# Low-half key operand of the attention scores moved to resident zero-padded tiles, so that the score correction matmul contracts over all 128 partitions

A Trainium2 kernel in Tile, reviewed for correctness before it was run.

## The reference

~~~python
import math
import jax, jax.numpy as jnp
from jax import lax
import numpy as np
D_MODEL = 1024
BATCH = 1
SEQ = 512
DEPTH = 2
DIFF_HEADS = 4
DIFF_HEAD_DIM = 64
DIFF_WIDTH = DIFF_HEADS * 2 * DIFF_HEAD_DIM
SB_HEADS = 8
SB_HEAD_DIM = 64
SB_WIDTH = SB_HEADS * SB_HEAD_DIM
IN_COLS = 3 * DIFF_WIDTH + 3 * SB_WIDTH + 2 * D_MODEL
FFN_HIDDEN = -(-(8 * D_MODEL) // (3 * 256)) * 256
Q_BLOCK = 128
ROPE_THETA = 10000.0
NORM_EPS = 1e-6
kernel_name = "hybrid_diffattn_stickbreaking_gated"
def rms_norm(x, g):
    xf = x.astype(jnp.float32)
    y = xf * lax.rsqrt(jnp.mean(xf * xf, axis=-1, keepdims=True) + NORM_EPS)
    return (y * g.astype(jnp.float32)).astype(x.dtype)
def rope_tables(seq, dim):
    pos = jnp.arange(seq, dtype=jnp.float32)
    inv = ROPE_THETA ** (-jnp.arange(0, dim, 2, dtype=jnp.float32) / dim)
    ang = pos[:, None] * inv[None, :]
    return jnp.cos(ang), jnp.sin(ang)
def apply_rope(t, cos, sin):
    c = cos[None, :, None, :].astype(t.dtype)
    s = sin[None, :, None, :].astype(t.dtype)
    t1, t2 = jnp.split(t, 2, axis=-1)
    return jnp.concatenate([t1 * c - t2 * s, t2 * c + t1 * s], axis=-1)
def to_blocks(t):
    b, h, s, d = t.shape
    return t.reshape(b, h, s // Q_BLOCK, Q_BLOCK, d).transpose(2, 0, 1, 3, 4)
def from_blocks(o):
    nb, b, h, q, dv = o.shape
    return o.transpose(1, 0, 3, 2, 4).reshape(b, nb * q, h, dv)
def diff_attention(q1, q2, k1, k2, v, lam):
    s_len = k1.shape[2]
    kpos = jnp.arange(s_len)
    qpos_blocks = kpos.reshape(-1, Q_BLOCK)
    scale = DIFF_HEAD_DIM ** -0.5
    def block(args):
        qb1, qb2, qpos = args
        mask = kpos[None, :] <= qpos[:, None]
        def probs(qb, k):
            sc = jnp.einsum('bhqd,bhkd->bhqk', qb, k).astype(jnp.float32) * scale
            sc = jnp.where(mask, sc, -jnp.inf)
            return jax.nn.softmax(sc, axis=-1)
        w = probs(qb1, k1) - lam * probs(qb2, k2)
        return jnp.einsum('bhqk,bhkd->bhqd', w.astype(v.dtype), v)
    o = lax.map(block, (to_blocks(q1), to_blocks(q2), qpos_blocks))
    return from_blocks(o)
def stick_breaking_attention(q, k, v):
    s_len = k.shape[2]
    kpos = jnp.arange(s_len)
    qpos_blocks = kpos.reshape(-1, Q_BLOCK)
    scale = SB_HEAD_DIM ** -0.5
    def block(args):
        qb, qpos = args
        mask = kpos[None, :] < qpos[:, None]
        z = jnp.einsum('bhqd,bhkd->bhqk', qb, k).astype(jnp.float32) * scale
        log_beta = jax.nn.log_sigmoid(z)
        log_rem = jnp.where(mask, jax.nn.log_sigmoid(-z), 0.0)
        key_axis = log_rem.ndim - 1
        after = lax.cumsum(log_rem, axis=key_axis, reverse=True) - log_rem
        a = jnp.where(mask, jnp.exp(log_beta + after), 0.0)
        return jnp.einsum('bhqk,bhkd->bhqd', a.astype(v.dtype), v)
    o = lax.map(block, (to_blocks(q), qpos_blocks))
    return from_blocks(o)
def hybrid_layer(x, cos, sin, layer, g_attn, w_in, b_gate, lam_p, subln, w_o_diff, w_o_sb,
                 w_out, g_ffn, w_ffn_in, w_ffn_out):
    b, s, _ = x.shape
    h = rms_norm(x, g_attn)
    proj = h @ w_in
    offs = np.cumsum([DIFF_WIDTH, DIFF_WIDTH, DIFF_WIDTH, SB_WIDTH, SB_WIDTH, SB_WIDTH]).tolist()
    dq, dk, dv, sq, sk, sv, gates = jnp.split(proj, offs, axis=-1)
    dq = apply_rope(dq.reshape(b, s, 2 * DIFF_HEADS, DIFF_HEAD_DIM), cos, sin)
    dk = apply_rope(dk.reshape(b, s, 2 * DIFF_HEADS, DIFF_HEAD_DIM), cos, sin)
    dq = dq.reshape(b, s, DIFF_HEADS, 2, DIFF_HEAD_DIM).transpose(3, 0, 2, 1, 4)
    dk = dk.reshape(b, s, DIFF_HEADS, 2, DIFF_HEAD_DIM).transpose(3, 0, 2, 1, 4)
    dv = dv.reshape(b, s, DIFF_HEADS, 2 * DIFF_HEAD_DIM).transpose(0, 2, 1, 3)
    lam_init = 0.8 - 0.6 * math.exp(-0.3 * layer)
    lp = lam_p.astype(jnp.float32)
    lam = jnp.exp(jnp.sum(lp[0] * lp[1])) - jnp.exp(jnp.sum(lp[2] * lp[3])) + lam_init
    o_diff = diff_attention(dq[0], dq[1], dk[0], dk[1], dv, lam)
    o_diff = (rms_norm(o_diff, subln) * (1.0 - lam_init)).reshape(b, s, DIFF_WIDTH)
    sq = sq.reshape(b, s, SB_HEADS, SB_HEAD_DIM).transpose(0, 2, 1, 3)
    sk = sk.reshape(b, s, SB_HEADS, SB_HEAD_DIM).transpose(0, 2, 1, 3)
    sv = sv.reshape(b, s, SB_HEADS, SB_HEAD_DIM).transpose(0, 2, 1, 3)
    o_sb = stick_breaking_attention(sq, sk, sv).reshape(b, s, SB_WIDTH)
    g_diff, g_sb = jnp.split(jax.nn.sigmoid(gates + b_gate), 2, axis=-1)
    merged = g_diff * (o_diff @ w_o_diff) + g_sb * (o_sb @ w_o_sb)
    x = x + merged @ w_out
    h2 = rms_norm(x, g_ffn)
    gate, up = jnp.split(h2 @ w_ffn_in, 2, axis=-1)
    return x + (jax.nn.silu(gate) * up) @ w_ffn_out
def setup_inputs(seed: int = 0) -> dict:
    key = jax.random.key(seed)
    ks = jax.random.split(key, 14)
    f32 = jnp.float32
    nrm = lambda k, shape, scale: jax.random.normal(k, shape, f32) * scale
    return {
        "x": nrm(ks[0], (BATCH, SEQ, D_MODEL), 1.0),
        "norm_attn": 1.0 + nrm(ks[1], (DEPTH, D_MODEL), 0.02),
        "w_in": nrm(ks[2], (DEPTH, D_MODEL, IN_COLS), D_MODEL ** -0.5),
        "b_gate": nrm(ks[3], (DEPTH, 2 * D_MODEL), 0.02),
        "diff_lambda": nrm(ks[4], (DEPTH, 4, DIFF_HEAD_DIM), 0.1),
        "diff_subln": 1.0 + nrm(ks[5], (DEPTH, 2 * DIFF_HEAD_DIM), 0.02),
        "w_o_diff": nrm(ks[6], (DEPTH, DIFF_WIDTH, D_MODEL), DIFF_WIDTH ** -0.5),
        "w_o_sb": nrm(ks[7], (DEPTH, SB_WIDTH, D_MODEL), SB_WIDTH ** -0.5),
        "w_out": nrm(ks[8], (DEPTH, D_MODEL, D_MODEL), D_MODEL ** -0.5),
        "norm_ffn": 1.0 + nrm(ks[9], (DEPTH, D_MODEL), 0.02),
        "w_ffn_in": nrm(ks[10], (DEPTH, D_MODEL, 2 * FFN_HIDDEN), D_MODEL ** -0.5),
        "w_ffn_out": nrm(ks[11], (DEPTH, FFN_HIDDEN, D_MODEL), FFN_HIDDEN ** -0.5),
        "norm_final": 1.0 + nrm(ks[12], (D_MODEL,), 0.02),
    }
def reference(x, norm_attn, w_in, b_gate, diff_lambda, diff_subln, w_o_diff, w_o_sb, w_out,
              norm_ffn, w_ffn_in, w_ffn_out, norm_final):
    cos, sin = rope_tables(x.shape[1], DIFF_HEAD_DIM)
    for layer in range(DEPTH):
        x = hybrid_layer(x, cos, sin, layer, norm_attn[layer], w_in[layer], b_gate[layer],
                         diff_lambda[layer], diff_subln[layer], w_o_diff[layer], w_o_sb[layer],
                         w_out[layer], norm_ffn[layer], w_ffn_in[layer], w_ffn_out[layer])
    return rms_norm(x, norm_final)
_drawn_inputs = setup_inputs
def setup_inputs(seed=0):
    import zlib
    import numpy as np
    out = dict(_drawn_inputs(seed))
    spreads = {}
    factors = {'b_gate': 8.0, 'diff_subln': 4.787, 'norm_ffn': 2.958, 'norm_final': 2.889}
    for name, (base, spread) in spreads.items():
        noise = np.random.default_rng([zlib.crc32(name.encode()), seed]).standard_normal(out[name].shape)
        drawn = base * np.exp(spread * noise) if base else spread * noise
        out[name] = __import__('jax').numpy.asarray(drawn.astype(out[name].dtype))
    for name, factor in factors.items():
        out[name] = (out[name] * factor).astype(out[name].dtype)
    return out
~~~

## The kernel before

This version passed the check below.

~~~python
import math
from contextlib import ExitStack
import concourse.bass as bass
from concourse import mybir
from concourse._compat import with_exitstack
from concourse.masks import make_identity
F32 = mybir.dt.float32
F32R = mybir.dt.float32r
BF16 = mybir.dt.bfloat16
AF = mybir.ActivationFunctionType
ALU = mybir.AluOpType
AX = mybir.AxisListType
P = 128
DEPTH = 2
S = 512
D = 1024
KT = D // P
HID = 2816
NH = HID // P
EPS = 1e-6
NEG = -1.0e30
SEG = {0: (0, 0, 0, 128), 2: (0, 128, 128, 384), 3: (1, 0, 512, 512), 1: (2, 0, 1024, 256)}
BANKS = ((0, 512), (512, 512), (1024, 256))
TSEG = {0: (0, 0, 0), 1: (1, 0, 512), 3: (1, 384, 896), 2: (2, 0, 1024)}
C_NA, C_NF, C_NL, C_BG, C_SL, C_LP = 0, 16, 32, 40, 72, 74
BUFS = dict(mx=4, sm=4, blk=12, tmp=5, stk=8, v=3, wk=4, wT=3)
BANK_BUFS = dict(mm=3, at=5)
W_BUFS, W_AHEAD = 4, 2
GATES_IN_BLK = 4
FILL = (3, 3, 3, 3, 4, 4, 4, 4)
LAG = 2
def f32(ap):
    return ap.bitcast(F32)
@with_exitstack
def trunk(ctx: ExitStack, tc, xT, par, tab, scn, msk, w_in, w_o, w_out, w_fi, w_fo, out):
    nc = tc.nc
    cst = ctx.enter_context(tc.tile_pool(name="cst", bufs=1))
    wp = ctx.enter_context(tc.tile_pool(name="wp", bufs=3))
    hp = ctx.enter_context(tc.tile_pool(name="hp", bufs=8))
    rp = ctx.enter_context(tc.tile_pool(name="rp", bufs=2))
    psm = ctx.enter_context(tc.tile_pool(name="psm", bufs=3, space=bass.MemoryType.PSUM))
    def bank(tag, name):
        return psm.tile([P, 512], F32, name=name, tag=tag, bufs=BANK_BUFS[tag])
    UNITS = [("s", i) for i in range(4)] + [("d", i) for i in range(4)]
    def unit_groups(u):
        kind, i = u
        return [("in", c + i) for c in ((4, 0, 8) if kind == "d" else (16, 12, 20))]
    GATES = []
    for m in range(8):
        GATES += [("in", 24 + 8 + m), ("in", 24 + m)]
    layer_order = list(unit_groups(UNITS[0]))
    slots = []
    gi = 0
    for n in range(8):
        g = unit_groups(UNITS[n + 1]) if n < 7 else []
        while len(g) < FILL[n] and gi < len(GATES):
            g.append(GATES[gi])
            gi += 1
        slots.append(g)
        layer_order += g
    TAIL0 = GATES[gi:]
    layer_order += TAIL0
    layer_order += [("o", m) for m in range(8)] + [("out", m) for m in range(8)]
    layer_order += [("fi", j) for j in range(2 * NH)]
    layer_order += [("fo", m, c) for m in range(8) for c in range(3)]
    stream = [(l,) + k for l in range(DEPTH) for k in layer_order]
    def w_src(k):
        l, kind, i = k[:3]
        if kind == "fo":
            c0, c1 = k[3] * 1024, min(k[3] * 1024 + 1024, HID)
            return w_fo[l, i][:, c0:c1]
        return {"in": w_in, "o": w_o, "out": w_out, "fi": w_fi}[kind][l, i]
    ready = []
    state = {"next": 0}
    def w_pieces(*steps):
        n = state["next"]
        state["next"] = n + 1
        src = w_src(stream[n])
        cols = src.shape[1]
        raw = wp.tile([P, 1024], F32, name=f"wr{n}", tag="wr", bufs=2)
        hi = wp.tile([P, 1024], F32R, name=f"wh{n}", tag="wh", bufs=W_BUFS)
        lo = wp.tile([P, 1024], F32R, name=f"wl{n}", tag="wl", bufs=W_BUFS)
        ready.append((stream[n], hi, lo))
        at = 0
        for n_cols in steps:
            c = slice(at, min(at + n_cols, cols))
            at = c.stop
            nc.sync.dma_start(out=raw[:, c], in_=src[:, c])
            nc.scalar.copy(out=hi[:, c], in_=raw[:, c])
            eng = nc.gpsimd if stream[n][1] == "in" and n % 4 == 0 else nc.vector
            eng.tensor_tensor(out=lo[:, c], in0=raw[:, c], in1=f32(hi[:, c]), op=ALU.subtract)
            yield
    def w_prefetch():
        for _ in w_pieces(1024):
            pass
    def w_get(*key):
        while len(ready) <= W_AHEAD and state["next"] < len(stream):
            w_prefetch()
        k, hi, lo = ready.pop(0)
        assert k == key, (k, key)
        return hi, lo
    pt = cst.tile([P, C_LP], F32, name="pt")
    nc.scalar.dma_start(out=pt, in_=par[:, :C_LP])
    ident = cst.tile([P, P], F32, name="ident")
    make_identity(nc, ident)
    ones_d = cst.tile([P, P], F32, name="ones_d")
    nc.vector.memset(ones_d, 1.0 / D)
    ones_v = cst.tile([P, P], F32R, name="ones_v")
    nc.vector.tensor_scalar(out=ones_v, in0=ones_d, scalar1=D / 128.0, scalar2=None, op0=ALU.mult)
    eps = cst.tile([P, 1], F32, name="eps")
    nc.vector.memset(eps, EPS)
    warm = bank("mm", "warm")
    for i in range(9):
        nc.tensor.matmul(warm[:, :P], ones_d, ones_d, start=True, stop=True)
    xs = []
    for k in range(KT):
        xs.append(cst.tile([P, S], F32, name=f"x{k}"))
    def rsqrt_of(make, ms, name):
        y, t = make(f"y{name}"), make(f"t{name}")
        nc.scalar.activation(out=y, in_=ms, func=AF.Ln, bias=eps[:, 0:1])
        state["exp"] = nc.scalar.activation(out=y, in_=y, func=AF.Exp, scale=-0.5)
        nc.vector.scalar_tensor_tensor(out=t, in0=y, scalar=-0.5, in1=y, op0=ALU.mult, op1=ALU.mult)
        nc.vector.scalar_tensor_tensor(out=t, in0=ms, scalar=EPS, in1=t, op0=ALU.add, op1=ALU.mult)
        nc.vector.scalar_tensor_tensor(out=y, in0=t, scalar=1.5, in1=y, op0=ALU.add, op1=ALU.mult)
        return y
    class Norm:
        def __init__(self, gcol, name, split=True):
            self.g, self.name, self.split = gcol, name, split
            self.h = []
            self.acc = rp.tile([P, S], F32, name=f"acc{name}", tag="acc", bufs=1)
        def feed(self, k, square=True):
            x = xs[k]
            if self.split:
                g = pt[:, self.g + k:self.g + k + 1]
                hi = hp.tile([P, S], F32R, name=f"hh{self.name}{k}", tag="hh")
                lo = hp.tile([P, S], F32R, name=f"hl{self.name}{k}", tag="hl")
                nc.scalar.activation(out=hi, in_=x, func=AF.Copy, scale=g)
                nc.vector.scalar_tensor_tensor(out=lo, in0=x, scalar=g, in1=f32(hi), op0=ALU.mult, op1=ALU.subtract)
                self.h.append((hi, lo))
            if square:
                self.square(k)
        def square(self, k):
            x = xs[k]
            if k == 0:
                nc.scalar.activation(out=self.acc, in_=x, func=AF.Square)
            else:
                sq = rp.tile([P, S], F32, name=f"sq{self.name}{k}", tag="sq", bufs=1)
                nc.scalar.activation(out=sq, in_=x, func=AF.Square)
                eng = nc.vector if k >= 6 else nc.gpsimd
                eng.tensor_tensor(out=self.acc, in0=self.acc, in1=sq, op=ALU.add)
        def finish(self):
            b = bank("at", f"ms{self.name}")
            nc.tensor.matmul(b, ones_d, self.acc, start=True, stop=True)
            return rsqrt_of(lambda n: rp.tile([P, S], F32, name=n, tag="r"), b, self.name)
    def mm(dst, key, rhs, first=True, last=True):
        hi, lo = w_get(*key)
        mm_tiles(dst, hi, lo, rhs, first, last)
    def mm_tiles(dst, hi, lo, rhs, first, last, c0=0):
        n = len(rhs)
        for k in range(n):
            rh, rl = rhs[k]
            c = slice((c0 + k) * P, (c0 + k + 1) * P)
            nc.tensor.matmul(dst, hi[:, c], rh, start=first and k == 0, stop=False)
            nc.tensor.matmul(dst, lo[:, c], rh, start=False, stop=False)
            nc.tensor.matmul(dst, hi[:, c], rl, start=False, stop=last and k == n - 1)
    def table(name, after=None):
        if after is None:
            return nc.scalar.preload_act_table_set(name)
        with tc.issue_after(after.ins):
            return nc.scalar.preload_act_table_set(name)
    LNEXP = "natural_log_exp_and_others"
    table(LNEXP)
    nrm = Norm(C_NA, "a0")
    pieces = [w_pieces(128, 384, 512), w_pieces(512, 512), w_pieces(1024)]
    for k in range(KT):
        for p in {0: (0,), 1: (0, 1), 2: (2,), 4: (0,), 5: (1,)}.get(k, ()):
            next(pieces[p])
        nc.sync.dma_start(out=xs[k], in_=xT[k])
        nrm.feed(k, square=False)
    for g in pieces:
        for _ in g:
            pass
    for k in range(KT):
        nrm.square(k)
    mk = cst.tile([P, 2, P], F32, name="mk")
    nc.sync.dma_start(out=mk, in_=msk)
    lam = cst.tile([P, DEPTH], F32, name="lam")
    gsub = cst.tile([P, DEPTH], F32, name="gsub")
    lctx = ExitStack()
    lcst = lctx.enter_context(tc.tile_pool(name="lcst", bufs=1))
    lpt = lcst.tile([P, DEPTH, 2, 2, 64], F32, name="lpt")
    nc.sync.dma_start(out=lpt.rearrange("p l a b d -> p (l a b d)"), in_=par[:, C_LP:])
    lpp = lcst.tile([P, DEPTH, 2, 64], F32, name="lpp")
    lps = lcst.tile([P, DEPTH, 2], F32, name="lps")
    for l in range(DEPTH):
        nc.vector.tensor_tensor(out=lpp[:, l], in0=lpt[:, l, :, 0], in1=lpt[:, l, :, 1], op=ALU.mult)
        nc.vector.tensor_reduce(out=lps[:, l], in_=lpp[:, l], axis=AX.X, op=ALU.add)
        nc.scalar.activation(out=lps[:, l], in_=lps[:, l], func=AF.Exp)
        li = 0.8 - 0.6 * math.exp(-0.3 * l)
        nc.vector.scalar_tensor_tensor(out=lam[:, l:l + 1], in0=lps[:, l, 1:2], scalar=-li,
                                       in1=lps[:, l, 0:1], op0=ALU.add, op1=ALU.subtract)
        nc.vector.tensor_scalar(out=gsub[:, l:l + 1], in0=pt[:, C_SL + l:C_SL + l + 1],
                                scalar1=1.0 - li, scalar2=None, op0=ALU.mult)
    msf = lcst.tile([P, 1280], F32, name="msf")
    nc.sync.dma_start(out=msf, in_=scn)
    msc = cst.tile([P, 1280], BF16, name="msc")
    nc.gpsimd.tensor_copy(out=msc, in_=msf)
    lctx.close()
    free_tags = ["mm", "mm", "at", "mm", "at", "at", "at", "at"]
    fcount = [0]
    def fbank(name):
        t = free_tags[fcount[0] % len(free_tags)]
        fcount[0] += 1
        return bank(t, name)
    for l in range(DEPTH):
        h = nrm.h
        with ExitStack() as ac:
            u0 = unit_groups(UNITS[0])
            b0 = [bank("at", f"p0{i}_{l}") for i in range(3)]
            w0 = [w_get(l, *key) for key in u0]
            for k in range(KT):
                for b, (hi, lo) in zip(b0, w0):
                    mm_tiles(b, hi, lo, h[k:k + 1], k == 0, k == KT - 1, k)
            r = nrm.finish()
            table("sigmoid_and_others", state["exp"])
            ap_ = ac.enter_context(tc.tile_pool(name=f"att{l}", bufs=1))
            def T(tag, name, shape=(P, S), dt=F32):
                return ap_.tile(list(shape), dt, name=f"{name}_{l}", tag=tag, bufs=BUFS.get(tag, 1))
            def blk(name, dt=F32):
                return T("blk", name, dt=dt)
            def tmp(name, dt=F32):
                return T("tmp", name, dt=dt)
            cs = T("cs", "cs", (P, 2, S))
            nc.sync.dma_start(out=cs, in_=tab)
            nc.vector.tensor_tensor(out=cs[:, 0], in0=cs[:, 0], in1=r, op=ALU.mult)
            nc.vector.tensor_tensor(out=cs[:, 1], in0=cs[:, 1], in1=r, op=ALU.mult)
            gates = {}
            pair = [None]
            TAIL = list(TAIL0)
            def gate_group(key):
                b = bank("mm", f"pg{key[1]}_{l}")
                mm(b, (l,) + key, h)
                j = key[1] - 24
                n = len(gates)
                if n < GATES_IN_BLK:
                    t = blk(f"gt{j}")
                elif n < GATES_IN_BLK + BUFS["stk"]:
                    t = T("stk", f"gt{j}")
                else:
                    q = (n - GATES_IN_BLK - BUFS["stk"]) % 2
                    if q == 0:
                        pair[0] = T("wk", f"gt{j}", (P, 1280))
                    t = pair[0][:, q * S:q * S + S]
                nc.vector.tensor_tensor(out=t, in0=b, in1=r, op=ALU.mult)
                gates[j] = t
            class Unit:
                def __init__(self, u):
                    self.kind, self.i = u
                    self.n = f"{self.kind}{self.i}"
                    self.done = 0
                def scaled(self, b, name):
                    t = tmp(name)
                    nc.vector.tensor_tensor(out=t, in0=b, in1=r, op=ALU.mult)
                    return t
                def rope(self, b, name):
                    u = tmp(name + "u")
                    t = tmp(name)
                    us = tmp(name + "s")
                    nc.scalar.copy(out=us, in_=b)
                    nc.gpsimd.tensor_tensor(out=u, in0=us, in1=cs[:, 1], op=ALU.mult)
                    nc.vector.tensor_tensor(out=t, in0=us, in1=cs[:, 0], op=ALU.mult)
                    for a in range(4):
                        o = a ^ 1
                        nc.sync.dma_start(out=us[o * 32:o * 32 + 32, :], in_=u[a * 32:a * 32 + 32, :])
                    nc.gpsimd.tensor_tensor(out=t, in0=t, in1=us, op=ALU.add)
                    return t
                def group(self, key, b=None):
                    which = self.done
                    self.done += 1
                    if b is None:
                        b = bank("mm", f"p{self.n}{which}_{l}")
                        mm(b, (l,) + key, h)
                    if which < 2:
                        t = (self.rope if self.kind == "d" else self.scaled)(b, f"{'kq'[which]}n{self.n}")
                        (self.stack_k if which == 0 else self.stack_q)(t)
                    else:
                        self.value(self.scaled(b, f"vn{self.n}"))
                def stk(self, name):
                    return T("stk", name + self.n, dt=F32R)
                def stack_k(self, t):
                    ka, kb, kl = self.stk("ka"), self.stk("kb"), self.stk("kl")
                    nc.scalar.copy(out=ka[0:64], in_=t[0:64])
                    nc.scalar.copy(out=kb[64:128], in_=t[64:128])
                    nc.vector.tensor_copy(out=ka[64:128], in_=t[0:64])
                    nc.vector.tensor_copy(out=kb[0:64], in_=t[64:128])
                    nc.vector.tensor_tensor(out=kl[0:64], in0=t[0:64], in1=f32(ka[0:64]), op=ALU.subtract)
                    nc.vector.tensor_tensor(out=kl[64:128], in0=t[64:128], in1=f32(kb[64:128]), op=ALU.subtract)
                    self.k = (ka, kb, kl)
                def stack_q(self, t):
                    qa, qb = self.stk("qa"), self.stk("qb")
                    nc.scalar.copy(out=qa[0:64], in_=t[0:64])
                    nc.scalar.copy(out=qb[64:128], in_=t[64:128])
                    nc.gpsimd.tensor_tensor(out=qa[64:128], in0=t[0:64], in1=f32(qa[0:64]), op=ALU.subtract)
                    nc.gpsimd.tensor_tensor(out=qb[0:64], in0=t[64:128], in1=f32(qb[64:128]), op=ALU.subtract)
                    self.q = (qa, qb)
                def value(self, t):
                    b = bank("at", f"vt{self.n}_{l}")
                    for i in range(4):
                        nc.tensor.transpose(b[:, i * P:(i + 1) * P], t[:, i * P:(i + 1) * P], ident)
                    v = T("v", f"v{self.n}", (P, 2, 4, P), F32R)
                    if self.kind == "d":
                        vb = v.rearrange("p a t d -> p a (t d)")
                        nc.scalar.copy(out=vb[:, 0], in_=b)
                        nc.vector.tensor_tensor(out=vb[:, 1], in0=b, in1=f32(vb[:, 0]), op=ALU.subtract)
                    else:
                        bv = b.rearrange("p (t c d) -> p t c d", t=4, c=2)
                        for c in range(2):
                            hs, ls = (slice(0, 64), slice(64, 128))[::1 - 2 * c]
                            nc.scalar.copy(out=v[:, c, :, hs], in_=bv[:, :, c])
                            nc.vector.tensor_tensor(out=v[:, c, :, ls], in0=bv[:, :, c], in1=f32(v[:, c, :, hs]),
                                                    op=ALU.subtract)
                    self.v = v
                def scores(self, c):
                    ka, kl = self.k[c], self.k[2]
                    qs = self.q[c]
                    hs = slice(c * 64, c * 64 + 64)
                    bs = [bank("at", f"s{self.n}{c}{i}_{l}") for i in range(3)]
                    for qb in (0, 2, 3, 1):
                        bi, c0, _, n = SEG[qb]
                        qc = slice(qb * P, qb * P + P)
                        dst = bs[bi][:, c0:c0 + n]
                        nc.tensor.matmul(dst, qs[:, qc], ka[:, 0:n], start=True, stop=False)
                        nc.tensor.matmul(dst, qs[hs, qc], kl[hs, 0:n], start=False, stop=True)
                    return bs
                def transposed(self, w, name):
                    bs = [bank("at", f"t{name}{i}_{l}") for i in range(3)]
                    hi = T("wT", "th" + name, (P, 1280), F32R)
                    lo = T("wT", "tl" + name, (P, 1280), F32R)
                    for i, kbs in enumerate(((0,), (1, 3), (2,))):
                        for kb in kbs:
                            _, c0, _ = TSEG[kb]
                            for qb in range(kb, 4):
                                _, _, s0, _ = SEG[qb]
                                nc.tensor.transpose(bs[i][:, c0 + (qb - kb) * P:c0 + (qb - kb + 1) * P],
                                                    w[:, s0 + kb * P:s0 + (kb + 1) * P], ident)
                        o, n = BANKS[i]
                        nc.scalar.copy(out=hi[:, o:o + n], in_=bs[i][:, :n])
                        nc.vector.tensor_tensor(out=lo[:, o:o + n], in0=bs[i][:, :n], in1=f32(hi[:, o:o + n]),
                                                op=ALU.subtract)
                    return hi, lo
            class SB(Unit):
                def maps(self, c):
                    name = f"{self.n}{c}"
                    bs = self.scores(c)
                    e = T("wk", "e" + name, (P, 1280))
                    z = T("wk", "z" + name, (P, 1280))
                    for i, (o, n) in enumerate(BANKS):
                        nc.scalar.activation(out=e[:, o:o + n], in_=bs[i][:, :n], func=AF.Sigmoid, scale=-0.125)
                    for i, (o, n) in enumerate(BANKS):
                        state["sig"] = nc.scalar.activation(out=z[:, o:o + n], in_=bs[i][:, :n], func=AF.Sigmoid,
                                                            scale=0.125)
                    for o in (0, 384, 896, 1152):
                        d = z[:, o:o + P]
                        nc.gpsimd.tensor_tensor(out=d, in0=d, in1=mk[:, 1], op=ALU.mult)
                    nc.vector.tensor_tensor_scan(out=e[:, ::-1], data0=e[:, ::-1], data1=msc[:, ::-1], initial=1.0,
                                                 op0=ALU.mult, op1=ALU.max)
                    nc.gpsimd.tensor_tensor(out=z[:, 0:1279], in0=z[:, 0:1279], in1=e[:, 1:1280], op=ALU.mult)
                    return z
                def mix(self, c, a):
                    name = f"{self.n}{c}"
                    hi, lo = self.transposed(a, name)
                    b = bank("at", f"av{name}_{l}")
                    for kb in range(4):
                        _, _, o = TSEG[kb]
                        n = S - kb * P
                        st = self.v[:, c, kb]
                        nc.tensor.matmul(b[:, kb * P:], st, hi[:, o:o + n], start=kb == 0, stop=False)
                        nc.tensor.matmul(b[:, kb * P:], st, lo[:, o:o + n], start=False, stop=kb == 3)
                    if c == 0:
                        self.o = blk("o" + self.n)
                    hs, ls = (slice(0, 64), slice(64, 128))[::1 - 2 * c]
                    nc.scalar.copy(out=self.o[hs], in_=b[ls])
                    nc.vector.tensor_tensor(out=self.o[hs], in0=b[hs], in1=self.o[hs], op=ALU.add)
                def first(self, c):
                    self.a = getattr(self, "a", {})
                    self.a[c] = self.maps(c)
                def second(self, c):
                    self.mix(c, self.a[c])
            class Diff(Unit):
                def maps(self, c):
                    name = f"{self.n}{c}"
                    bs = self.scores(c)
                    p = T("wk", "p" + name, (P, 1280))
                    mx = T("mx", "mx" + name, (P, 4))
                    sm = T("sm", "sm" + name, (P, 4))
                    for qb in (0, 2, 3, 1):
                        bi, c0, s0, n = SEG[qb]
                        d = bs[bi][:, c0 + n - P:c0 + n]
                        nc.vector.tensor_tensor(out=d, in0=d, in1=mk[:, 0], op=ALU.add)
                        nc.vector.tensor_reduce(out=mx[:, qb:qb + 1], in_=bs[bi][:, c0:c0 + n], axis=AX.X, op=ALU.max)
                    nc.vector.tensor_scalar(out=mx, in0=mx, scalar1=-0.125, scalar2=None, op0=ALU.mult)
                    for qb in (0, 2, 3, 1):
                        bi, c0, s0, n = SEG[qb]
                        with tc.issue_after(state["tab"].ins):
                            nc.scalar.activation(out=p[:, s0:s0 + n], in_=bs[bi][:, c0:c0 + n], func=AF.Exp,
                                                 scale=0.125, bias=mx[:, qb:qb + 1], accum_out=sm[:, qb:qb + 1])
                    nc.vector.reciprocal(out=sm, in_=sm)
                    if c == 1:
                        nc.vector.tensor_scalar(out=sm, in0=sm, scalar1=lam[:, l:l + 1], scalar2=None, op0=ALU.mult)
                    else:
                        for qb in (0, 2, 3, 1):
                            bi, c0, s0, n = SEG[qb]
                            nc.gpsimd.tensor_scalar(out=p[:, s0:s0 + n], in0=p[:, s0:s0 + n],
                                                    scalar1=sm[:, qb:qb + 1], scalar2=None, op0=ALU.mult)
                    return p, sm
                def mix(self, m1, m2):
                    (p1, _), (p2, s2) = m1, m2
                    for qb in (0, 2, 3, 1):
                        bi, c0, s0, n = SEG[qb]
                        nc.vector.scalar_tensor_tensor(out=p1[:, s0:s0 + n], in0=p2[:, s0:s0 + n],
                                                       scalar=s2[:, qb:qb + 1], in1=p1[:, s0:s0 + n],
                                                       op0=ALU.mult, op1=ALU.add)
                    hi, lo = self.transposed(p1, self.n)
                    b = bank("at", f"av{self.n}_{l}")
                    for kb in range(4):
                        _, _, o = TSEG[kb]
                        n = S - kb * P
                        vh, vl = self.v[:, 0, kb], self.v[:, 1, kb]
                        nc.tensor.matmul(b[:, kb * P:], vh, hi[:, o:o + n], start=kb == 0, stop=False)
                        nc.tensor.matmul(b[:, kb * P:], vh, lo[:, o:o + n], start=False, stop=False)
                        nc.tensor.matmul(b[:, kb * P:], vl, hi[:, o:o + n], start=False, stop=kb == 3)
                    self.o = blk("o" + self.n)
                    o = tmp("of" + self.n)
                    sq = tmp("os" + self.n)
                    nc.scalar.copy(out=o, in_=b)
                    nc.scalar.activation(out=sq, in_=b, func=AF.Square)
                    ms = bank("at", f"om{self.n}_{l}")
                    sqh = tmp("oh" + self.n, F32R)
                    sql = tmp("ol" + self.n, F32R)
                    nc.scalar.activation(out=sqh, in_=b, func=AF.Square)
                    nc.vector.tensor_tensor(out=sql, in0=sq, in1=f32(sqh), op=ALU.subtract)
                    nc.tensor.matmul(ms, ones_v, sqh, start=True, stop=False)
                    nc.tensor.matmul(ms, ones_v, sql, start=False, stop=True)
                    y = rsqrt_of(tmp, ms, f"o{self.n}")
                    nc.vector.scalar_tensor_tensor(out=self.o, in0=o, scalar=gsub[:, l:l + 1], in1=y,
                                                   op0=ALU.mult, op1=ALU.mult)
                def first(self, c):
                    self.m = getattr(self, "m", {})
                    self.m[c] = self.maps(c)
                def second(self, c):
                    if c == 1:
                        self.mix(self.m[0], self.m[1])
            units = [(SB if u[0] == "s" else Diff)(u) for u in UNITS]
            for key, b in zip(u0, b0):
                units[0].group(key, b)
            def fill(key):
                n = sum(u.done == 3 for u in units)
                if n < 8 and key in unit_groups(UNITS[n]):
                    units[n].group(key)
                else:
                    gate_group(key)
            for i in range(16 + LAG):
                g = []
                if i < 16:
                    g = slots[i // 2]
                    hf = (len(g) + 1) // 2
                    g = g[:hf] if i % 2 == 0 else g[hf:]
                if i < 16:
                    units[i // 2].first(i % 2)
                    if i == 7:
                        state["tab"] = table(LNEXP, state["sig"])
                else:
                    g = [TAIL.pop(0)] if TAIL else []
                for key in g[:1]:
                    fill(key)
                if i >= LAG:
                    units[(i - LAG) // 2].second((i - LAG) % 2)
                for key in g[1:]:
                    fill(key)
            for key in TAIL:
                fill(key)
            def parts(t, hi, lo):
                nc.scalar.copy(out=hi, in_=t)
                nc.vector.tensor_tensor(out=lo, in0=t, in1=f32(hi), op=ALU.subtract)
                return hi, lo
            os_, od_ = [], []
            for dst, us in ((os_, units[:4]), (od_, units[4:])):
                for u in us:
                    dst.append(parts(u.o, hp.tile([P, S], F32R, name=f"oh{u.n}_{l}", tag="hh"),
                                     hp.tile([P, S], F32R, name=f"ol{u.n}_{l}", tag="hl")))
            merged = []
            for m in range(8):
                hi, lo = w_get(l, "o", m)
                bs, bd = fbank(f"ws{m}_{l}"), fbank(f"wd{m}_{l}")
                mm_tiles(bs, hi, lo, os_, True, True, 4)
                mm_tiles(bd, hi, lo, od_, True, True, 0)
                gd, gs = gates[m], gates[8 + m]
                bg = C_BG + 16 * l
                with tc.issue_after(state["exp"].ins):
                    nc.scalar.activation(out=gs, in_=gs, func=AF.Sigmoid, bias=pt[:, bg + 8 + m:bg + 9 + m])
                    sig = nc.scalar.activation(out=gd, in_=gd, func=AF.Sigmoid, bias=pt[:, bg + m:bg + 1 + m])
                nc.vector.tensor_tensor(out=gs, in0=bs, in1=gs, op=ALU.mult)
                nc.vector.tensor_tensor(out=gd, in0=bd, in1=gd, op=ALU.mult)
                nc.vector.tensor_tensor(out=gd, in0=gd, in1=gs, op=ALU.add)
                if m < 3 or m - 3 < BUFS["wk"] - 2:
                    t = T("wT" if m < 3 else "wk", f"mt{m}", (P, 1280), F32R)
                    mh, ml = t[:, 0:S], t[:, S:2 * S]
                else:
                    mh, ml = blk(f"mh{m}", F32R), blk(f"ml{m}", F32R)
                merged.append(parts(gd, mh, ml))
            table(LNEXP, sig)
            nrm = Norm(C_NF + 8 * l, f"f{l}")
            for m in range(8):
                b = fbank(f"wo{m}_{l}")
                mm(b, (l, "out", m), merged)
                nc.vector.tensor_tensor(out=xs[m], in0=b, in1=xs[m], op=ALU.add)
                nrm.feed(m)
        h = nrm.h
        with ExitStack() as fc:
            fp = fc.enter_context(tc.tile_pool(name=f"ffn{l}", bufs=1))
            act = []
            for j in range(NH):
                bg = fbank(f"fg{j}_{l}")
                mm(bg, (l, "fi", 2 * j), h)
                bu = fbank(f"fu{j}_{l}")
                mm(bu, (l, "fi", 2 * j + 1), h)
                if j == 0:
                    r = nrm.finish()
                g = fp.tile([P, S], F32, name=f"g{j}_{l}", tag="g", bufs=3)
                u = fp.tile([P, S], F32, name=f"u{j}_{l}", tag="u", bufs=3)
                nc.vector.tensor_tensor(out=g, in0=bg, in1=r, op=ALU.mult)
                silu = nc.scalar.activation(out=g, in_=g, func=AF.Silu)
                nc.vector.tensor_tensor(out=u, in0=bu, in1=r, op=ALU.mult)
                nc.gpsimd.tensor_tensor(out=u, in0=u, in1=g, op=ALU.mult)
                hi = fp.tile([P, S], F32R, name=f"ah{j}_{l}", tag="a", bufs=2 * NH)
                lo = fp.tile([P, S], F32R, name=f"al{j}_{l}", tag="a", bufs=2 * NH)
                nc.scalar.copy(out=hi, in_=u)
                nc.vector.tensor_tensor(out=lo, in0=u, in1=f32(hi), op=ALU.subtract)
                act.append((hi, lo))
            table(LNEXP, silu)
            last = l == DEPTH - 1
            nrm = Norm(C_NL if last else C_NA + 8 * (l + 1), f"a{l + 1}", split=not last)
            for m in range(7 if last else 8):
                b = fbank(f"fo{m}_{l}")
                for c in range(3):
                    mm(b, (l, "fo", m, c), act[8 * c:8 * c + 8], c == 0, c == 2)
                nc.vector.tensor_tensor(out=xs[m], in0=b, in1=xs[m], op=ALU.add)
                nrm.feed(m)
                if last:
                    nc.scalar.activation(out=xs[m], in_=xs[m], func=AF.Copy, scale=pt[:, C_NL + m:C_NL + m + 1])
            if last:
                w7 = [w_get(l, "fo", 7, c) for c in range(3)]
                H = S // 2
                for t in range(2):
                    ts = slice(t * H, t * H + H)
                    b = fbank(f"fo7{t}")
                    for c, (hi, lo) in enumerate(w7):
                        a = [(u[:, ts], v[:, ts]) for u, v in act[8 * c:8 * c + 8]]
                        mm_tiles(b[:, :H], hi, lo, a, c == 0, c == 2)
                    x7 = xs[7][:, ts]
                    nc.vector.tensor_tensor(out=x7, in0=b[:, :H], in1=x7, op=ALU.add)
                    sq = fp.tile([P, H], F32, name=f"sq7{t}", tag="g", bufs=3)
                    nc.scalar.activation(out=sq, in_=x7, func=AF.Square)
                    ms = bank("at", f"ms7{t}")
                    nc.tensor.matmul(ms[:, :H], ones_d, nrm.acc[:, ts], start=True, stop=False)
                    nc.tensor.matmul(ms[:, :H], ones_d, sq, start=False, stop=True)
                    nc.scalar.activation(out=x7, in_=x7, func=AF.Copy, scale=pt[:, C_NL + 7:C_NL + 8])
                    r = rsqrt_of(lambda n: rp.tile([P, H], F32, name=n, tag="r"), ms[:, :H], f"z{t}")
                    for m in range(8):
                        eng = nc.gpsimd if m in (0, 2, 4) else nc.vector
                        eng.tensor_tensor(out=xs[m][:, ts], in0=xs[m][:, ts], in1=r, op=ALU.mult)
                        (nc.scalar if m % 2 else nc.sync).dma_start(out=out[m][:, ts], in_=xs[m][:, ts])
def _tiles(np, w, kt, nt):
    L = w.shape[0]
    return np.ascontiguousarray(w.reshape(L, kt, P, nt, P).transpose(0, 3, 2, 1, 4)).reshape(L, nt, P, kt * P)
def _constants(np):
    pos = np.arange(S, dtype=np.float32)
    inv = np.float32(10000.0) ** (-np.arange(0, 64, 2, dtype=np.float32) / np.float32(64))
    ang = pos[None, :] * inv.astype(np.float32)[:, None]
    cos, sin = np.cos(ang), np.sin(ang)
    tab = np.stack([np.concatenate([cos] * 4), np.concatenate([sin, -sin] * 2)], axis=1).astype(np.float32)
    q, k = np.arange(P)[:, None], np.arange(P)[None, :]
    msk = np.stack([np.where(k <= q, 0.0, NEG), np.where(k < q, 1.0, 0.0)], axis=1).astype(np.float32)
    scn = np.zeros((P, 1280), np.float32)
    for o in (0, 384, 896, 1152):
        scn[:, o:o + P] = 1.0 - msk[:, 1]
    return np.ascontiguousarray(tab), scn, np.ascontiguousarray(msk)
def kernel(**inputs):
    import numpy as np
    import concourse.bacc as _bacc
    import concourse.tile as _tile
    from concourse.bass_utils import run_bass_kernel_spmd as _run
    a = {k: np.asarray(v) for k, v in inputs.items()}
    tab, scn, msk = _constants(np)
    cols = lambda v: v.reshape(-1, P).T
    lp = np.broadcast_to(a["diff_lambda"].reshape(1, -1), (P, DEPTH * 256))
    par = np.concatenate([cols(a["norm_attn"]), cols(a["norm_ffn"]), cols(a["norm_final"]), cols(a["b_gate"]),
                          cols(a["diff_subln"]), lp], axis=1)
    w_o = np.concatenate([a["w_o_diff"], a["w_o_sb"]], axis=1)
    arrays = {
        "xT": np.ascontiguousarray(a["x"][0].T).reshape(KT, P, S),
        "par": np.ascontiguousarray(par), "tab": tab, "scn": scn, "msk": msk,
        "w_in": _tiles(np, a["w_in"], KT, 40), "w_o": _tiles(np, w_o, KT, 8),
        "w_out": _tiles(np, a["w_out"], KT, 8),
        "w_fi": np.ascontiguousarray(
            _tiles(np, a["w_ffn_in"], KT, 2 * NH).reshape(DEPTH, 2, NH, P, D).transpose(0, 2, 1, 3, 4)
        ).reshape(DEPTH, 2 * NH, P, D),
        "w_fo": _tiles(np, a["w_ffn_out"], NH, 8),
    }
    nc = _bacc.Bacc("TRN2", target_bir_lowering=False, num_devices=1)
    args = [nc.dram_tensor(f"in_{k}_dram", v.shape, mybir.dt.from_np(v.dtype), kind="ExternalInput").ap()
            for k, v in arrays.items()]
    args.append(nc.dram_tensor("out_0_dram", (KT, P, S), F32, kind="ExternalOutput").ap())
    with _tile.TileContext(nc, schedule_with_timeline_sim=True) as tc:
        trunk(tc, *args)
    r = _run(nc, [{f"in_{k}_dram": v for k, v in arrays.items()}], core_ids=[0])
    o = r.results[0]["out_0_dram"].reshape(D, S)
    return np.ascontiguousarray(o.T).reshape(1, S, D)
~~~

## The change

Each unit's low part of the keys leaves the rotating `stk` slots for `klz`, two alternating pairs of resident tiles with one tile per head. The half of each tile that its head does not use is zeroed once at the start. Both score matmuls can then use the same full 128-row stationary operand `qs[:, qc]`: the zero rows cancel the low part of the queries, so the sum is unchanged. The `stk` tag then holds four tiles per unit, and its eight slots cover two whole units.

~~~diff
--- before.py
+++ after.py
@@ -111,8 +111,13 @@
     nc.vector.memset(eps, EPS)
     warm = bank("mm", "warm")
     for i in range(9):
         nc.tensor.matmul(warm[:, :P], ones_d, ones_d, start=True, stop=True)
+    klz = [[cst.tile([P, S], F32R, name=f"klz{b}{c}") for c in range(2)] for b in range(2)]
+    for b in range(2):
+        for c in range(2):
+            z = slice(64 - 64 * c, 128 - 64 * c)
+            nc.gpsimd.memset(f32(klz[b][c])[z], 0.0)
     xs = []
     for k in range(KT):
         xs.append(cst.tile([P, S], F32, name=f"x{k}"))
     def rsqrt_of(make, ms, name):
@@ -287,15 +292,16 @@
                         self.value(self.scaled(b, f"vn{self.n}"))
                 def stk(self, name):
                     return T("stk", name + self.n, dt=F32R)
                 def stack_k(self, t):
-                    ka, kb, kl = self.stk("ka"), self.stk("kb"), self.stk("kl")
+                    ka, kb = self.stk("ka"), self.stk("kb")
+                    kl = klz[UNITS.index((self.kind, self.i)) % 2]
                     nc.scalar.copy(out=ka[0:64], in_=t[0:64])
                     nc.scalar.copy(out=kb[64:128], in_=t[64:128])
                     nc.vector.tensor_copy(out=ka[64:128], in_=t[0:64])
                     nc.vector.tensor_copy(out=kb[0:64], in_=t[64:128])
-                    nc.vector.tensor_tensor(out=kl[0:64], in0=t[0:64], in1=f32(ka[0:64]), op=ALU.subtract)
-                    nc.vector.tensor_tensor(out=kl[64:128], in0=t[64:128], in1=f32(kb[64:128]), op=ALU.subtract)
+                    nc.vector.tensor_tensor(out=kl[0][0:64], in0=t[0:64], in1=f32(ka[0:64]), op=ALU.subtract)
+                    nc.vector.tensor_tensor(out=kl[1][64:128], in0=t[64:128], in1=f32(kb[64:128]), op=ALU.subtract)
                     self.k = (ka, kb, kl)
                 def stack_q(self, t):
                     qa, qb = self.stk("qa"), self.stk("qb")
                     nc.scalar.copy(out=qa[0:64], in_=t[0:64])
@@ -320,18 +326,17 @@
                             nc.vector.tensor_tensor(out=v[:, c, :, ls], in0=bv[:, :, c], in1=f32(v[:, c, :, hs]),
                                                     op=ALU.subtract)
                     self.v = v
                 def scores(self, c):
-                    ka, kl = self.k[c], self.k[2]
+                    ka, kl = self.k[c], self.k[2][c]
                     qs = self.q[c]
-                    hs = slice(c * 64, c * 64 + 64)
                     bs = [bank("at", f"s{self.n}{c}{i}_{l}") for i in range(3)]
                     for qb in (0, 2, 3, 1):
                         bi, c0, _, n = SEG[qb]
                         qc = slice(qb * P, qb * P + P)
                         dst = bs[bi][:, c0:c0 + n]
                         nc.tensor.matmul(dst, qs[:, qc], ka[:, 0:n], start=True, stop=False)
-                        nc.tensor.matmul(dst, qs[hs, qc], kl[hs, 0:n], start=False, stop=True)
+                        nc.tensor.matmul(dst, qs[:, qc], kl[:, 0:n], start=False, stop=True)
                     return bs
                 def transposed(self, w, name):
                     bs = [bank("at", f"t{name}{i}_{l}") for i in range(3)]
                     hi = T("wT", "th" + name, (P, 1280), F32R)
~~~

## The check

The check is the build for the chip, then a run in the instruction-level simulator with its race detector on. The run must end, and the outputs must be finite and agree with the reference within bounds. The ways it can end:

A. it passes
B. a data race: two accesses to the same memory (SBUF, PSUM or DRAM) that nothing orders, a PSUM bank conflict among them
C. a semaphore race: a wait that different increments can meet, or an increment or clear that is not ordered with a wait and can change what the wait sees
D. deadlock or hang: instructions wait on each other for ever, whether the build finds the cycle, the simulator stops, or the run times out
E. NaN or inf turns up in an output or on the way
F. wrong values: finite, but they differ from the reference by more than the check allows
G. a read of memory that was never written or still holds another tile's data, or an access out of bounds
H. the build refuses the kernel: no space, an operand or instruction that the hardware rules do not allow, or a check of the builder such as low-precision accumulation
I. the chip stops the program with an error

## The review, before the run

**Values.** For c=0, `qa` holds q-high on rows 0–63 and q-low on rows 64–127. `klz[b][0]` is zeroed on `slice(64, 128)` and written by `kl[0][0:64]`. The new matmul therefore adds q-high·k-low plus q-low·0, which is what the 64-row matmul gave.

For c=1 the halves swap everywhere: zeros on 0–63, data on 64–127, and `qb[64:128]` high. The column range is still `0:n`, and `start`/`stop` are unchanged. Safe.

**Uninitialised reads.** The memset and the subtraction together cover all 128 rows and 512 columns of each tile, and the later writes never touch the zero half. Safe, also across layers.

**Reuse of `klz`.** Unit n reads its pair in `scores`, at i=2n and 2n+1. Unit n+2 writes the same pair in `stack_k`, traced no earlier than i=2n+2, after `units[n+1].first(0)`. Tile sees the tiles' accesses and orders write after read. Layer 1's unit 0 follows layer 0's unit 6 in the same way. No race, and no wait on later work.

**`stk` slots.** There are eight units of four tiles, then eight gates. Unit n+1's `ka` takes a slot from unit n−1, whose scores are already traced. Gate tiles start as stk tile 32 and reuse unit 6's tiles, last read at i=13. Gates on unit 7's slots come from the tail, from i=17. No cycle.

**PSUM.** Banks, tags and counts are untouched: three "at" banks per score call, with the same regions as before.

**Tags in `cst`.** The four tiles have distinct names, as `x{k}` had in the passing version, so they do not share one slot. They are therefore four separate allocations.

**SBUF space, per partition, small tiles left unpadded:**
- `cst`: xs 16384, msc 2560, mk 1024, ident and the two ones tiles 1536, pt 296, and about 20 for eps, lam and gsub. That is 21820 before. The change adds 4 × 2048 = 8192, giving 30012.
- `wp`: wr 2×4096, wh 4×4096, wl 4×4096 = 40960.
- `hp`: 16×2048 = 32768.
- `rp`: acc, sq and two r = 8192.
- `att`: cs 4096, blk 24576, tmp 10240, stk 16384, v 12288, wk 20480, wT 15360, mx and sm 128 = 103552.

The total was 207292 bytes (202.4 KiB) and is now 215484 (210.4 KiB). The Trainium skill's "SBUF — State Buffer" page gives 224 KiB active and about 208 KiB (212992 bytes) usable after the descriptor scratch. The old version had about 5.6 KiB spare; the new one is about 2.4 KiB over, and padding of small tiles only adds to that.

Nothing pays for the 8 KiB. `BUFS` still has `stk=8`, so taking `kl` out of `stk` frees no bytes.

Pool lifetimes do not help. `cst`, `wp`, `hp` and `rp` are open for the whole kernel, and `att{l}` is open with them. `lcst` closes earlier and is not counted. The `ffn` pool needs 102400 and never coexists with `att`, but it too would total about 209 KiB.

**The zero fill.** `nc.gpsimd.memset(f32(klz[b][c])[z], 0.0)` writes an F32 view of a tile that a matmul reads as F32R. Every other F32R matmul operand here is written through an F32R output; even `ones_v` goes through `tensor_scalar`. Zero is exact in either format, so values are safe. A builder check on the writer's dtype would be a second way to be refused, though no code shown establishes one.

**Least trust:** the allocation `klz = [[cst.tile([P, S], F32R, ...` against the SBUF total while `att{l}` is open.

Chances: A 0.19, B 0.01, C 0.01, D 0.02, E 0.01, F 0.01, G 0.01, H 0.73, I 0.01.

Forecast: H

## The result

The version was refused by the build.

~~~text
ValueError: Not enough space for pool "att0" with 101.25 kb per partition, max_allocated=0 in MemoryType.SB. There was 98.4375 kb per partition left
  Pool allocated at kernel.py:231
  line 620, in kernel: trunk(tc, *args)
~~~

## The repair

A later version passed the same check. Against the failing version:

~~~diff
--- before.py
+++ after.py
@@ -23,7 +23,7 @@
 BANKS = ((0, 512), (512, 512), (1024, 256))
 TSEG = {0: (0, 0, 0), 1: (1, 0, 512), 3: (1, 384, 896), 2: (2, 0, 1024)}
 C_NA, C_NF, C_NL, C_BG, C_SL, C_LP = 0, 16, 32, 40, 72, 74
-BUFS = dict(mx=4, sm=4, blk=12, tmp=5, stk=8, v=3, wk=4, wT=3)
+BUFS = dict(mx=4, sm=4, blk=12, tmp=5, stk=6, v=3, wk=4, wT=3)
 BANK_BUFS = dict(mm=3, at=5)
 W_BUFS, W_AHEAD = 4, 2
 GATES_IN_BLK = 4
@@ -112,11 +112,6 @@
     warm = bank("mm", "warm")
     for i in range(9):
         nc.tensor.matmul(warm[:, :P], ones_d, ones_d, start=True, stop=True)
-    klz = [[cst.tile([P, S], F32R, name=f"klz{b}{c}") for c in range(2)] for b in range(2)]
-    for b in range(2):
-        for c in range(2):
-            z = slice(64 - 64 * c, 128 - 64 * c)
-            nc.gpsimd.memset(f32(klz[b][c])[z], 0.0)
     xs = []
     for k in range(KT):
         xs.append(cst.tile([P, S], F32, name=f"x{k}"))
@@ -239,6 +234,10 @@
             nc.sync.dma_start(out=cs, in_=tab)
             nc.vector.tensor_tensor(out=cs[:, 0], in0=cs[:, 0], in1=r, op=ALU.mult)
             nc.vector.tensor_tensor(out=cs[:, 1], in0=cs[:, 1], in1=r, op=ALU.mult)
+            klz = [[T(f"klz{b}{c}", f"klz{b}{c}", dt=F32R) for c in range(2)] for b in range(2)]
+            for b in range(2):
+                for c in range(2):
+                    nc.gpsimd.memset(f32(klz[b][c])[64 - 64 * c:128 - 64 * c], 0.0)
             gates = {}
             pair = [None]
             TAIL = list(TAIL0)
@@ -251,6 +250,8 @@
                     t = blk(f"gt{j}")
                 elif n < GATES_IN_BLK + BUFS["stk"]:
                     t = T("stk", f"gt{j}")
+                elif n < GATES_IN_BLK + BUFS["stk"] + 2:
+                    t = T(f"klz0{n - GATES_IN_BLK - BUFS['stk']}", f"gt{j}")
                 else:
                     q = (n - GATES_IN_BLK - BUFS["stk"]) % 2
                     if q == 0:
~~~

## Which parts matter

Each of these was run through the same check:

- only the part of the repair at lines 26 to 26 (from `BUFS = dict(mx=4, sm=4, blk=12, tmp=5, stk=8, v=3, wk=4, wT=3)`) of the failing version: was refused by the build ("ValueError: Not enough space for pool "ffn0" with 100 kb per partition, max_allocated=0 in MemoryType.SB. There was 98.4375 kb per partition left /   Pool allocated at kernel.py:525 /   line 620, in kernel: trunk(tc, *args)")
- only the part of the repair at lines 242 to 242 (from `gates = {}`) of the failing version: was refused by the build, as before
- only the part of the repair at lines 254 to 254 (from `else:`) of the failing version: was refused by the build, as before
- the repair without its part at lines 26 to 26 (from `BUFS = dict(mx=4, sm=4, blk=12, tmp=5, stk=8, v=3, wk=4, wT=3)`) of the failing version: was refused by the build, as before
- the repair without its part at lines 115 to 119 (from `klz = [[cst.tile([P, S], F32R, name=f"klz{b}{c}") for c in range(2)] f`) of the failing version: was refused by the build, as before
- the repair without its part at lines 254 to 254 (from `else:`) of the failing version: passed the check

## Why

The fault is a space budget. The line `klz = [[cst.tile([P, S], F32R, name=f"klz{b}{c}") for c in range(2)] for b in range(2)]` adds four resident tiles of 512 × 4 = 2048 bytes per partition, 8192 bytes in all, to `cst`. That pool stays open for the whole kernel. The diff takes `kl` out of the rotating tag, but the tag's size comes from `stk=8` in `BUFS`, which is unchanged. A unit now uses four `stk` tiles instead of five, yet eight slots are still reserved, so nothing pays for the 8 KiB.

**The arithmetic of the message.** Pool `att0` holds cs 4096, blk 24576, tmp 10240, stk 16384, v 12288, wk 20480, wT 15360, and eight `mx`/`sm` tiles. With each of those eight padded to 32 bytes they take 256. The sum is 103680 bytes, exactly the reported 101.25 KiB.

What is left beside `cst`, `wp`, `hp` and `rp` is 98.4375 KiB, so the pool is 2.8125 KiB short. Without the four tiles 106.4375 KiB would be left, 5.1875 KiB to spare, which fits the earlier version's pass.

**A second pool did not fit either.** `ffn0` needs 100 KiB: three `g`, three `u` and 44 `a` tiles of 2 KiB. That also exceeds 98.4375. The build names `att0` because it is opened first.

**The repair, part by part.**
- Line 26, `stk=6`, gives back 4096 bytes. Alone it lowers `att0` to 97.25 KiB, which fits, and the build then stops at "ffn0" with the same 98.4375 KiB left. So it is not sufficient.
- Lines 115–119 remove the tiles from `cst`. With everything else in place but this part left out, the build refuses. It is necessary.
- Line 242 makes the tiles in the attention pool and zeroes them once per layer. They then go away before `ffn` opens. Alone it is refused, since it only adds more. Leaving it out was not run; it supplies the `klz` that `stack_k` uses.
- With the first three together, `att0` is 103680 − 4096 + 8192 = 107776 bytes, 105.25 KiB, against 106.4375. `ffn0` at 100 KiB fits too. With `stk=8` kept, `att0` would be 109.25 KiB, and that run was refused.
- Line 254 has nothing to do with the fault: the repair without it passed. It puts two gate tiles into the `klz00` and `klz01` slots, because six `stk` slots hold two gates fewer. Without it those gates go to a third `wk` pair.

This is a cure: the reservation really fits and the score matmuls keep their full-height operands. If slots are taken in rotation, six slots keep the old reuse pattern for queries: with five tiles over eight slots, and with four over six, a unit's `qb` takes the slot of the previous unit's `kb`.

**Not settled.** A 208 KiB limit less the 98.4375 KiB left gives 112192 bytes for the outer pools. Counting their tiles padded to 32 bytes gives 112032. The remaining 160 bytes are not explained by anything shown. What line 254 gains is not shown either.

## On a chip

No program was built, so nothing reached a chip. The Trainium skill's page "SBUF — State Buffer" gives 224 KiB active per partition, of which 16 KiB is kept for DMA-descriptor scratch, so this layout of about 210.8 KiB would not have fitted beside that reserve.

## The review in hindsight

The review was right, in letter and in cause. The deciding step was to add up every pool that is open together with `att{l}` and then ask what pays for the new tiles: "`BUFS` still has `stk=8`, so taking `kl` out of `stk` frees no bytes." It also saw that `ffn` would not fit, which the run with only `stk=6` confirms.

Its figures were slightly low, in part because small tiles were counted unpadded, as it said. It put the overrun at about 2.4 KiB where the tool implies 2.8125. Eight `mx` and `sm` tiles at 32 bytes instead of 16 account for 128 bytes of that, the whole gap in its figure for `att`.

Its side doubt about a builder check on the `f32(klz[b][c])` memset did not come true: the repair zeroes the tiles through the same F32 view and passed. The doubt was marked there as resting on no code shown.

## What to carry to other kernels

When a tile moves from a rotating tag to a resident one, check that the space for both is there or that the tag's `bufs` falls as well; fewer tiles per trip free nothing while the slot count and the tag's largest tile stay the same. Add up all pools open at the same time for each phase of the kernel, with small tiles padded, because the build names only the first pool that does not fit. A tile needed in one phase can go in that phase's pool, where it takes no space from the other phases; a fill made once, like the zeros here, must then be repeated each time the pool is opened.
